# A change to a kernel

A Trainium2 kernel in Tile for eight cores. Each change is traced through the code before it is run; then its result is given, and at the end why.

## The inputs

From the reference program:

~~~python
D_MODEL = 1024
BATCH = 1
SEQ = 256
DEPTH = 1
POOL_WIDTH = 512
POOL_WINDOWS = (2, 4, 8, 16)
POOL_GROUPS = len(POOL_WINDOWS)
POOL_GROUP_WIDTH = POOL_WIDTH // POOL_GROUPS
N_HEADS = 8
HEAD_DIM = 64
ATTN_WIDTH = N_HEADS * HEAD_DIM
N_IDX_HEADS = 4
IDX_DIM = 64
IDX_SCALE = (IDX_DIM ** -0.5) * (N_IDX_HEADS ** -0.5)
ATTN_SCALE = HEAD_DIM ** -0.5
TOPK_MAX = 256
Q_BLOCK = 128
REL_BUCKETS = 32
REL_MAX_DIST = 128
N_BRANCHES = 2
N_EXPERTS = 32
TOP_K_EXPERTS = 4
D_FF = D_MODEL
SWIGLU_LIMIT = 7.0
SWIGLU_ALPHA = 1.702
RMS_EPS = 1e-5
NEG_BIG = -1e30
SPLIT_SIZES = (POOL_WIDTH, ATTN_WIDTH, ATTN_WIDTH, ATTN_WIDTH,
               N_IDX_HEADS * IDX_DIM, IDX_DIM, N_IDX_HEADS, N_BRANCHES * D_MODEL)
D_IN = sum(SPLIT_SIZES)
kernel_name = "hybrid_pool_dsa_gated_moe_block"
_drawn_inputs = setup_float32
def setup_float32(seed: int = 0) -> dict:
    key = jax.random.key(0)
    ks = jax.random.split(key, 20)
    f32 = jnp.float32
    nrm = lambda k, shape, sc: jax.random.normal(k, shape, f32) * sc
    return {
        "x": nrm(ks[0], (BATCH, SEQ, D_MODEL), 1.0),
        "mix_norm": 1.0 + nrm(ks[1], (DEPTH, D_MODEL), 0.02),
        "w_in": nrm(ks[2], (DEPTH, D_MODEL, D_IN), D_MODEL ** -0.5),
        "pool_w": nrm(ks[3], (DEPTH, POOL_GROUPS, POOL_GROUP_WIDTH, POOL_GROUP_WIDTH), POOL_GROUP_WIDTH ** -0.5),
        "pool_scale": 1.0 + nrm(ks[4], (DEPTH, POOL_WIDTH), 0.1),
        "w_branch_pool": nrm(ks[5], (DEPTH, POOL_WIDTH, D_MODEL), POOL_WIDTH ** -0.5),
        "w_branch_attn": nrm(ks[6], (DEPTH, ATTN_WIDTH, D_MODEL), ATTN_WIDTH ** -0.5),
        "rel_bias": nrm(ks[7], (REL_BUCKETS, N_HEADS), 0.5),
        "w_out": nrm(ks[8], (DEPTH, D_MODEL, D_MODEL), D_MODEL ** -0.5),
        "ffn_norm": 1.0 + nrm(ks[9], (DEPTH, D_MODEL), 0.02),
        "w_router": nrm(ks[10], (DEPTH, D_MODEL, N_EXPERTS), D_MODEL ** -0.5),
        "b_router": nrm(ks[11], (DEPTH, N_EXPERTS), 0.01),
        "w1": nrm(ks[12], (DEPTH, N_EXPERTS, D_MODEL, 2 * D_FF), D_MODEL ** -0.5),
        "b1": nrm(ks[13], (DEPTH, N_EXPERTS, 2 * D_FF), 0.01),
        "w2": nrm(ks[14], (DEPTH, N_EXPERTS, D_FF, D_MODEL), D_FF ** -0.5),
        "b2": nrm(ks[15], (DEPTH, N_EXPERTS, D_MODEL), 0.01),
        "final_norm": 1.0 + nrm(ks[16], (D_MODEL,), 0.02),
    }
def setup_float32(seed=0):
    import zlib
    import numpy as np
    out = dict(_drawn_inputs(seed))
    spreads = {}
    factors = {'b1': 8.0, 'b2': 8.0, 'final_norm': 2.854}
    for name, (base, spread) in spreads.items():
        noise = np.random.default_rng([zlib.crc32(name.encode()), seed]).standard_normal(out[name].shape)
        drawn = base * np.exp(spread * noise) if base else spread * noise
        out[name] = __import__('jax').numpy.asarray(drawn.astype(out[name].dtype))
    for name, factor in factors.items():
        out[name] = (out[name] * factor).astype(out[name].dtype)
    return out
def setup_inputs():
    return {k: jnp.asarray(v).astype(jnp.bfloat16) for k, v in setup_float32(0).items()}
~~~

## The kernel

This version passes the check below.

~~~python
import math
from contextlib import ExitStack, nullcontext
import numpy as np
import concourse.bass as bass
from concourse import mybir
from concourse.kernels.custom_comms import mesh
BF = mybir.dt.bfloat16
F16 = mybir.dt.float16
F32 = mybir.dt.float32
ALU = mybir.AluOpType
ACTF = mybir.ActivationFunctionType
AX = mybir.AxisListType
ALL = ("core_a", "core_b", "hbm")
GROUPS = [list(range(8))]
NEG = -1e30
SENT = -3e38
CAP = 64
NS = 56
EPS = 1e-5
NBUF = 56
NBUF2 = 8
INFLIGHT = 4
def input_shard_spec():
    return {
        "pool_w": (None, ("core_a", "core_b"), None, "hbm"),
        "pool_scale": (None, ALL),
        "w_branch_pool": (None, None, ALL),
        "w_branch_attn": (None, None, ALL),
        "rel_bias": (None, ALL),
        "w_out": (None, ALL, None),
        "w1": (None, ALL, None, None),
        "b1": (None, ALL, None),
        "w2": (None, ALL, None, None),
        "b2": (None, ALL, None),
    }
def _bucket(n):
    n = np.maximum(n, 0)
    nf = np.maximum(n, 1).astype(np.float32)
    large = 16 + (np.log(nf / np.float32(16)) / np.float32(math.log(128 / 16)) * np.float32(16)).astype(np.int32)
    return np.where(n < 16, n, np.minimum(large, 31))
def _onehot():
    import ml_dtypes
    bf = ml_dtypes.bfloat16
    dist = 255 - np.arange(512)
    onehot = np.zeros((32, 512), np.float32)
    onehot[_bucket(dist), np.arange(512)] = 1.0
    return onehot.astype(bf)
def kernel(tc, ins, outs):
    nc = tc.nc
    out = outs[0]
    onehot_d = nc.inline_tensor(_onehot(), name="c_onehot")
    skew_d = nc.dram_tensor("skew_scratch", [1, 512], BF)
    w_in = ins["w_in"][0]
    w_in_k = w_in.rearrange("(k p) c -> p k c", p=128)
    pid = nc.sync.partition_id()
    pid_v = nc.vector.partition_id()
    pid_g = nc.gpsimd.partition_id()
    pg = pid // 2
    streams = (f"s{i}" for i in range(16))
    es = ExitStack()
    sb = es.enter_context(tc.tile_pool(name="sb", bufs=1))
    wp = es.enter_context(tc.tile_pool(name="wp", bufs=NBUF))
    mm = ExitStack()
    ea = ExitStack()
    A = ea.enter_context(tc.tile_pool(name="A", bufs=1))
    ps = mm.enter_context(tc.tile_pool(name="ps", bufs=1, space=bass.MemoryType.PSUM))
    def psum(name, tag, shape, dt=F32):
        return ps.tile(shape, dt, name=name, tag=tag)
    ld = nc.sync.dma_start
    gg = A.tile([16, 128], BF, name="gg")
    nc.scalar.dma_start(gg[0:8, :], ins["mix_norm"][0].rearrange("(k p) -> k p", p=128))
    nc.scalar.dma_start(gg[8:16, :], ins["ffn_norm"][0].rearrange("(k p) -> k p", p=128))
    xt = A.tile([128, 2, 1024], BF, name="xt")
    for t in range(2):
        ld(xt[:, t, :], ins["x"][0, t * 128 : (t + 1) * 128, :])
    widx = A.tile([128, 8, 324], BF, name="widx")
    ld(widx[:], w_in_k[:, :, 2048:2372])
    relb = A.tile([32, 1], BF, name="relb")
    ld(relb[:], ins["rel_bias"][:, :])
    oneh = A.tile([32, 512], BF, name="oneh")
    ld(oneh[:], onehot_d[:, :])
    wqkv = A.tile([128, 8, 3, 64], BF, name="wqkv")
    for j in (0, 1):
        ld(wqkv[:, :, j, :], w_in_k[:, :, bass.ds(pid * 64 + (512 + 512 * j), 64)])
    ld(wqkv[:, :, 2, :], w_in_k[:, :, bass.ds(pid * 64 + 1536, 64)])
    psc = A.tile([128, 1], BF, name="psc")
    ld(psc[0:64, :], ins["pool_scale"][0].rearrange("(p o) -> p o", o=1))
    wpool = A.tile([128, 8, 128], BF, name="wpool")
    ld(wpool[:], w_in_k[:, :, bass.ds(pg * 128, 128)])
    gq = sb.tile([4, 2, 256], BF, name="gq")
    ld(gq[:, 0, :], ins["ffn_norm"][0].rearrange("(q f) -> q f", q=4))
    ld(gq[:, 1, :], ins["final_norm"][:].rearrange("(q f) -> q f", q=4))
    wgate = A.tile([128, 8, 2, 128], BF, name="wgate")
    ld(wgate[:, :, 0, :], w_in_k[:, :, bass.ds(pid * 128 + 2372, 128)])
    poolw = A.tile([128, 64], BF, name="poolw")
    ld(poolw[:], ins["pool_w"][0, 0])
    ld(wgate[:, :, 1, :], w_in_k[:, :, bass.ds(pid * 128 + 3396, 128)])
    br = sb.tile([1, 32], BF, name="br")
    ld(br[:], ins["b_router"][0:1, :])
    wbr = sb.tile([128, 2, 4, 128], BF, name="wbr")
    ld(wbr[:, 1], ins["w_branch_pool"][0].rearrange("(q b) d -> q b d", b=4))
    ld(wbr[:, 0], ins["w_branch_attn"][0].rearrange("(q b) d -> q b d", b=4))
    wout = sb.tile([128, 1024], BF, name="wout")
    ld(wout[:], ins["w_out"][0])
    wr = sb.tile([128, 8, 32], BF, name="wr")
    ld(wr[:], ins["w_router"][0].rearrange("(k p) e -> p k e", p=128))
    bb = sb.tile([128, 2048], BF, name="bb")
    b1s, b2s = bb[0:4, :], bb[32:36, 0:1024]
    ld(b1s, ins["b1"][0])
    ld(b2s, ins["b2"][0])
    last = []
    def load_piece(n, src):
        second = NBUF <= len(last) < NBUF + NBUF2
        t = (wp2[0] if second else wp).tile([128, 1024], BF, name="wch", tag="wch2" if second else "wch")
        view = t[:] if n is None else t[:, 0 : 256 * n].rearrange("p (j d) -> p j d", j=n)
        i_ = nc.sync.dma_start(view, src)
        if len(last) >= INFLIGHT:
            tc.add_manual_dep(
                i_.ins,
                last[-INFLIGHT].ins.name,
                mybir.DependencyInfo(mybir.DependencyClass.Sync, mybir.DependencyReason.DATA),
                reason="pace",
            )
        last.append(i_)
        return view
    wp2 = []
    w1c, w2c = [], []
    def load_expert(e, up_only=None):
        if up_only is not False:
            w1c.append(
                [[load_piece(None, ins["w1"][0, e, 128 * k : 128 * k + 128, 1024 * i : 1024 * i + 1024]) for k in range(8)] for i in range(2)]
            )
        if up_only:
            return
        w2v = ins["w2"][0, e].rearrange("(h f p) d -> h p f d", h=2, p=128)
        def w2_piece(qq, h, c):
            return load_piece(4, w2v[h][:, :, 512 * c + 256 * qq : 512 * c + 256 * qq + 256])
        def w2_half(qq, h, c):
            return [load_piece(2, w2v[h][:, 2 * i : 2 * i + 2, 512 * c + 256 * qq : 512 * c + 256 * qq + 256]) for i in range(2)]
        if e < 3:
            w2c.append([[[w2_piece(qq, h, c) for c in range(2)] for h in range(2)] for qq in range(2)])
        else:
            w2c.append([[[w2_piece(0, h, c) for c in range(2)] for h in range(2)], [[[w2_piece(1, h, c)] if h + c < 2 else w2_half(1, h, c) for h in range(2)] for c in range(2)]])
    mhalf = sb.tile([128, 2], F32, name="mhalf")
    nc.gpsimd.memset(mhalf[:], -0.5)
    identf = sb.tile([128, 128], F32, name="identf")
    nc.gpsimd.memset(identf[:], 1.0)
    nc.gpsimd.affine_select(identf[:], identf[:], [[-1, 128]], ALU.is_equal, 0.0, base=0, channel_multiplier=1)
    identb = A.tile([128, 128], BF, name="identb")
    identh = sb.tile([128, 128], F16, name="identh")
    nc.vector.tensor_copy(identb[:], identf[:])
    nc.vector.tensor_copy(identh[:], identf[:])
    cneg = A.tile([128, 2, 256], F32, name="cneg")
    nc.gpsimd.memset(cneg[:], 0.0)
    for t in range(2):
        nc.gpsimd.affine_select(cneg[:, t, :], cneg[:, t, :], [[-1, 256]], ALU.is_ge, NEG, base=128 * t, channel_multiplier=1)
    onesh = sb.tile([128, 128], F16, name="onesh")
    nc.gpsimd.memset(onesh[:], 1.0)
    utri = sb.tile([128, 128], F16, name="utri")
    nc.gpsimd.affine_select(utri[:], onesh[:], [[1, 128]], ALU.is_gt, 0.0, base=0, channel_multiplier=-1)
    iota = sb.tile([128, CAP], F32, name="iota")
    nc.gpsimd.iota(iota[:], [[1, CAP]], base=0, channel_multiplier=0, allow_small_or_imprecise_dtypes=True)
    eq = sb.tile([4, 2, 4, 16], BF, name="eq")
    nc.gpsimd.memset(eq[:], 1.0)
    nc.gpsimd.affine_select(eq[:], eq[:], [[0, 2], [-1, 4], [0, 16]], ALU.is_equal, 0.0, base=0, channel_multiplier=1)
    ones1 = sb.tile([1, 32], F32, name="ones1")
    nc.gpsimd.memset(ones1[:], 1.0)
    warm = A.tile([1, 1], F32, name="warm")
    nc.scalar.activation(warm[:], mhalf[0:1, 0:1], ACTF.Exp)
    def rsqrt(dst, src):
        n, w = src.shape
        nc.gpsimd.tensor_scalar(dst[:], src[:], EPS, None, ALU.add)
        nc.gpsimd.tensor_tensor(dst[:], dst[:], mhalf[0:n, 0:w], ALU.pow)
    PE = mybir.EngineType.PE
    order = ExitStack()
    order.enter_context(tc.manual_schedule(engines={PE}))
    dummy = A.tile([128, 256], BF, name="dummy")
    nc.vector.memset(dummy[:], 0.0)
    spin = psum("spin", "bk6", [128, 256])
    def keep_busy(n, dst):
        for _ in range(n):
            nc.tensor.matmul(dst, dummy[:, 0:128], dummy[:], start=True, stop=True, skip_group_check=True)
    keep_busy(14, spin[:])
    gT_ps = psum("gT_ps", "bk2", [128, 16], BF)
    nc.tensor.transpose(gT_ps[:], gg[:], identb[0:16, 0:16])
    gT = sb.tile([128, 16], F32, name="gT")
    nc.vector.tensor_copy(gT[:], gT_ps[:])
    xhi = A.tile([128, 8, 256], F16, name="xhi")
    xlo = A.tile([128, 8, 256], F16, name="xlo")
    ss = A.tile([128, 2], F32, name="ss")
    rstd = sb.tile([128, 2], F32, name="rstd")
    xgs = []
    for t in range(2):
        pT = psum(f"pT{t}", f"bk{t}", [128, 8, 128], BF)
        for k in range(8):
            nc.tensor.transpose(pT[:, k, :], xt[:, t, 128 * k : 128 * k + 128], identb[:])
        for h in range(2):
            sl = slice(4 * h, 4 * h + 4)
            xg = A.tile([128, 4, 128], F32, name=f"xg{t}{h}")
            nc.vector.tensor_tensor(xg[:], pT[:, sl], gT[:, 4 * h : 4 * h + 4].unsqueeze(2).to_broadcast([128, 4, 128]), ALU.mult)
            nc.scalar.copy(xhi[:, sl, 128 * t : 128 * t + 128], xg[:])
            xgs.append((t, h, sl, xg))
    keep_busy(14, spin[:])
    for t, h, sl, xg in xgs:
        hi = xhi[:, sl, 128 * t : 128 * t + 128]
        lo_i = (nc.gpsimd if h else nc.vector).tensor_tensor(xlo[:, sl, 128 * t : 128 * t + 128], xg[:], hi, ALU.subtract)
    def later(i_):
        tc.add_manual_dep(i_.ins, lo_i.ins.name, mybir.DependencyInfo(mybir.DependencyClass.Sync, mybir.DependencyReason.DATA), reason="after the index")
    for t in range(2):
        junk = A.tile([128, 1024], BF, name=f"junk{t}", tag="junk")
        nc.scalar.activation(junk[:], xt[:, t, :], ACTF.Square, scale=1.0 / 32, accum_out=ss[:, t : t + 1])
    rsqrt(rstd, ss)
    def proj(pst, w, src=None, first=True, last=True):
        src = xhi if src is None else src
        for k in range(8):
            for o, w_ in zip(pst, w):
                nc.tensor.matmul(o, w_(k), src[:, k, :], start=(first and k == 0), stop=(last and k == 7), skip_group_check=True)
    qi = A.tile([128, 2, 256], F32, name="qi")
    ki = A.tile([128, 256], F32, name="ki")
    pk = psum("pk", "bk3", [128, 256])
    pq = [psum(f"pq{h}", f"bk{4 + h}", [128, 256]) for h in range(2)]
    idx = [([pk[0:64, :], pk[64:128, :]], [lambda k: widx[:, k, 256:320]] * 2)]
    for h in range(2):
        idx.append(([pq[h][:]], [lambda k, h=h: widx[:, k, 128 * h : 128 * h + 128]]))
    for pst, w in idx:
        proj(pst, w, xhi, True, False)
    rr_ps = psum("rr_ps", "bk7", [128, 512])
    nc.tensor.matmul(rr_ps[0:1, :], relb[:], oneh[:], start=True, stop=True)
    for pst, w in idx:
        proj(pst, w, xlo, False, True)
    rbc_ps = psum("rbc_ps", "bk2", [128, 256])
    for t in range(2):
        nc.tensor.matmul(rbc_ps[:, 128 * t : 128 * t + 128], rstd[:, t : t + 1].to_broadcast([128, 128]), identf[:], start=True, stop=True)
    rbc = A.tile([128, 256], F32, name="rbc")
    nc.scalar.copy(rbc[:], rbc_ps[:])
    nc.vector.tensor_tensor(ki[:], pk[:], rbc[:], ALU.mult)
    for h in range(2):
        nc.scalar.copy(qi[:, h, :], pq[h][:])
    wi = A.tile([128, 2, 4], F32, name="wi")
    pw = psum("pwi", "bk6", [128, 2, 4])
    for t in range(2):
        for i, src in enumerate((xhi, xlo)):
            for k in range(8):
                nc.tensor.matmul(pw[:, t, :], src[:, k, 128 * t : 128 * t + 128], widx[:, k, 320:324], start=(i + k == 0), stop=(i == 1 and k == 7))
    nc.vector.tensor_copy(wi[:], pw[:])
    score = []
    for t in (1, 0):
        S = 128 * (t + 1)
        banks = [psum(f"sc{t}_{j}", f"bk{(0 if t else 2) + j}", [128, 2, 256]) for j in range(2)]
        for h in range(4):
            j, i = h % 2, h // 2
            nc.tensor.matmul(
                banks[j][:, i, 0:S],
                qi[64 * j : 64 * j + 64, i, 128 * t : 128 * t + 128],
                ki[64 * j : 64 * j + 64, 0:S],
                start=True,
                stop=True,
                skip_group_check=True,
            )
        acc = cneg[:, t, 0:S]
        for h in range(4):
            j, i = h % 2, h // 2
            r = A.tile([128, 256], F32, name=f"relu{t}{h}", tag=f"relu{h}")
            nc.scalar.activation(r[:, 0:S], banks[j][:, i, 0:S], ACTF.Relu)
            a = A.tile([128, 256], F32, name=f"acc{t}{h}", tag=f"acc{t}{h % 2}")
            nc.vector.scalar_tensor_tensor(a[:, 0:S], r[:, 0:S], wi[:, t, h : h + 1], acc, ALU.mult, ALU.add)
            acc = a[:, 0:S]
        score.append((t, S, acc))
    order.close()
    rr = A.tile([1, 512], BF, name="rr")
    nc.scalar.copy(rr[:], rr_ps[0:1, :])
    nc.gpsimd.dma_start(skew_d[:], rr[:])
    hank = A.tile([128, 2, 256], BF, name="hank")
    for t in range(2):
        whole = skew_d[:]
        nc.gpsimd.dma_start(hank[:, t, :], bass.AP(tensor=whole.tensor, offset=whole.offset + 128 - 128 * t, ap=[[1, 128], [1, 256]]))
    flip = A.tile([128, 128], BF, name="flip")
    nc.gpsimd.memset(flip[:], 1.0)
    nc.gpsimd.affine_select(flip[:], flip[:], [[1, 128]], ALU.is_equal, 0.0, base=-127, channel_multiplier=1)
    qT = A.tile([64, 256], F16, name="qT")
    kT = A.tile([64, 256], F16, name="kT")
    pqk = psum("pqk", "bk4", [128, 256])
    pk2 = psum("pk2", "bk5", [128, 256])
    proj([pqk[0:64, :]], [lambda k: wqkv[:, k, 0, :]])
    proj([pk2[0:64, :]], [lambda k: wqkv[:, k, 1, :]])
    nc.vector.scalar_tensor_tensor(qT[:], pqk[0:64, :], 0.125, rbc[0:64, :], ALU.mult, ALU.mult)
    nc.vector.tensor_tensor(kT[:], pk2[0:64, :], rbc[0:64, :], ALU.mult)
    v = A.tile([128, 2, 64], F16, name="v")
    u = A.tile([128, 2, 128], F16, name="u")
    for t in range(2):
        pt = psum(f"ptok{t}", f"bk{6 + t}", [128, 192])
        for k in range(8):
            nc.tensor.matmul(pt[:, 0:64], xhi[:, k, 128 * t : 128 * t + 128], wqkv[:, k, 2, :], start=(k == 0), stop=(k == 7), skip_group_check=True)
            nc.tensor.matmul(pt[:, 64:192], xhi[:, k, 128 * t : 128 * t + 128], wpool[:, k, :], start=False, stop=(k == 7), skip_group_check=True)
        nc.scalar.mul(v[:, t, :], pt[:, 0:64], rstd[:, t : t + 1])
        nc.scalar.mul(u[:, t, :], pt[:, 64:192], rstd[:, t : t + 1])
    sg = sb.tile([128, 2, 256], F32, name="sg")
    for b in range(2):
        p = psum(f"pg{b}", f"bk{6 + b}", [128, 256])
        proj([p[:]], [lambda k, b=b: wgate[:, k, b, :]])
        zg = A.tile([128, 256], F32, name=f"zg{b}")
        nc.vector.tensor_tensor(zg[:], p[:], rbc[:], ALU.mult)
        nc.scalar.activation(sg[:, b, :], zg[:], ACTF.Tanh, scale=0.5)
        nc.gpsimd.tensor_scalar(sg[:, b, :], sg[:, b, :], 0.5, 0.5, ALU.mult, ALU.add)
    b1_ps = psum("b1_ps", "bk4", [128, 16, 4], BF)
    for ff in range(16):
        nc.tensor.transpose(b1_ps[:, ff, :], b1s[:, 128 * ff : 128 * ff + 128], identb[0:4, 0:4])
    b1T = sb.tile([128, 16, 4], F32, name="b1T")
    nc.scalar.copy(b1T[:], b1_ps[:])
    own = A.tile([128, 2, 2, 16], BF, name="own")
    eq16 = sb.tile([128, 16], F32, name="eq16")
    nc.vector.reduce_sum(eq16[:], identf[:].rearrange("p (b j) -> p j b", j=16), axis=mybir.AxisListType.X)
    fold = sb.tile([128, 2, 2, 16], F16, name="fold")
    later(nc.gpsimd.memset(own[:], 0.0))
    later(nc.gpsimd.memset(fold[:], 0.0))
    for j in range(2):
        nc.gpsimd.tensor_copy(own[:, j, j, :], identf[:, bass.ds(pid_g * 16, 16)])
        nc.gpsimd.tensor_copy(fold[:, j, j, :], eq16[:])
    wtab = A.tile([128, 2, 4], F32, name="wtab")
    for i in range(4):
        later(nc.gpsimd.memset(wtab[:, 0, i : i + 1], float(2 << i)))
        later(nc.gpsimd.memset(wtab[:, 1, i : i + 1], 1.0 / (2 << i)))
    wv, wi_ = (wtab[:, i, bass.ds(pid_g // 2, 1)] for i in range(2))
    band = A.tile([128, 256], F32, name="band")
    later(nc.gpsimd.iota(band[:], [[1, 256]], base=0, channel_multiplier=-1, allow_small_or_imprecise_dtypes=True))
    nc.gpsimd.tensor_scalar(band[:], band[:], wv, wi_, ALU.is_lt, ALU.mult)
    nc.gpsimd.affine_select(band[:], band[:], [[1, 256]], ALU.is_ge, 0.0, base=0, channel_multiplier=-1)
    first = A.tile([128, 16], F32, name="first")
    later(nc.gpsimd.iota(first[:], [[1, 16]], base=1, channel_multiplier=0, allow_small_or_imprecise_dtypes=True))
    nc.vector.reciprocal(first[:], first[:])
    nc.gpsimd.tensor_scalar(first[:], first[:], wi_, wv, ALU.max, ALU.mult)
    nc.gpsimd.tensor_tensor(first[:], first[:], band[:, 0:16], ALU.mult)
    apool = A.tile([128, 3, 128], F16, name="apool")
    nc.gpsimd.tensor_tensor(apool[:, 2, :], band[:, 0:128], identf[:], ALU.subtract)
    nc.gpsimd.tensor_copy(apool[:, 1, :], band[:, 128:256])
    nc.gpsimd.tensor_copy(apool[:, 0, 16:128], apool[:, 2, 16:128])
    nc.gpsimd.tensor_tensor(apool[:, 0, 0:16], first[:], identf[:, 0:16], ALU.subtract)
    mine_p = sb.tile([64, 256], F16, name="mine_p")
    mine_a = sb.tile([64, 256], F16, name="mine_a")
    pp = psum("pp", "bk5", [128, 256])
    nc.tensor.matmul(pp[:], u[:, 0, :], apool[:, 0:2, :].rearrange("p a t -> p (a t)"), start=True, stop=False, skip_group_check=True)
    nc.tensor.matmul(pp[:, 128:256], u[:, 1, :], apool[:, 2, :], start=False, stop=True, skip_group_check=True)
    pooled = A.tile([128, 256], F16, name="pooled")
    nc.scalar.copy(pooled[:], pp[:])
    pm = psum("pm", "bk6", [128, 256])
    nc.tensor.matmul(pm[0:64, :], poolw[:], pooled[:], start=True, stop=True)
    pscf = A.tile([128, 1], F32, name="pscf")
    nc.gpsimd.tensor_copy(pscf[0:64, :], psc[0:64, :])
    nc.scalar.mul(mine_p[:], pm[0:64, :], pscf[0:64, 0:1])
    every = sb.tile([128, 2, 4, 256], F16, name="every")
    def exchange_channels(i, mine):
        mesh.tile_mesh_allgather_device(
            tc, every[:, i], mine[:], "R (a b) f -> S (R a) b f", sizes={"a": 16, "b": 4}, replica_groups=GROUPS, stream=next(streams)
        )
    exchange_channels(1, mine_p)
    ownv = own[:].rearrange("p j i m -> p j (i m)")
    foldv = fold[:].rearrange("p j i m -> p j (i m)")
    def fold_rows(pz, land, extra):
        for j in range(2):
            for t in range(2):
                for q2 in range(2):
                    m = 2 * t + q2
                    q = 2 * q2 + j
                    if land is None:
                        l, rows = ownv[:, j, :], extra[:, t, 256 * q : 256 * q + 256]
                    else:
                        l, rows = foldv[:, j, :], land[:, t, 256 * q : 256 * q + 256]
                    nc.tensor.matmul(
                        pz[32 * m : 32 * m + 32, :], l, rows, start=(land is None and j == 0), stop=(j == 1), skip_group_check=True, tile_position=(0, 32 * m)
                    )
    po_ = psum("pown", "bk5", [128, 256])
    fold_rows(po_, None, xt)
    xown = sb.tile([128, 256], F32, name="xown")
    nc.scalar.copy(xown[:], po_[:])
    lgb = []
    for t, S, _ in score:
        pl = psum(f"pl{t}", f"bk{7 if t else 4}", [128, 256])
        nc.tensor.matmul(pl[:, 0:S], qT[:, 128 * t : 128 * t + 128], kT[:, 0:S], start=True, stop=False)
        nc.tensor.matmul(pl[:, 0:S], flip[:], hank[:, t, 0:S], start=False, stop=True)
        l = A.tile([128, 256], F32, name=f"lgb{t}")
        nc.vector.tensor_tensor(l[:, 0:S], pl[:, 0:S], cneg[:, t, 0:S], ALU.add)
        lgb.append(l)
    for (t, S, work), l in zip(score, lgb):
        m8 = A.tile([128, 8], F32, name=f"m8_{t}")
        for r in range(8):
            nc.vector.max(m8[:], work)
            nc.vector.match_replace(work, m8[:], work, SENT)
        l2 = A.tile([128, 256], F32, name=f"l2_{t}", tag=f"relu{2 * t}")
        nc.vector.tensor_scalar(l2[:, 0:S], work, SENT, NEG, ALU.not_equal, ALU.mult)
        m = A.tile([128, 1], F32, name=f"m_{t}")
        l3 = A.tile([128, 256], F32, name=f"l3_{t}", tag=f"relu{2 * t + 1}")
        nc.vector.tensor_tensor_reduce(l3[:, 0:S], l2[:, 0:S], l[:, 0:S], 1.0, SENT, ALU.add, ALU.max, m[:])
        nc.vector.tensor_scalar(m[:], m[:], -1.0, None, ALU.mult)
        p = A.tile([128, 256], F16, name=f"p_{t}")
        den = A.tile([128, 1], F32, name=f"den_{t}")
        nc.scalar.activation(p[:, 0:S], l3[:, 0:S], ACTF.Exp, bias=m[:], accum_out=den[:])
        nc.vector.reciprocal(den[:], den[:])
        nc.vector.tensor_scalar(p[:, 0:S], p[:, 0:S], den[:], None, ALU.mult)
        pTp = psum(f"pTp{t}", f"bk{0 + t}", [128, 2, 128], F16)
        pTs = A.tile([128, 2, 128], F16, name=f"pTs{t}")
        for c in range(t + 1):
            nc.tensor.transpose(pTp[:, c, :], p[:, 128 * c : 128 * c + 128], identh[:])
        nc.scalar.copy(pTs[:, 0 : t + 1, :], pTp[:, 0 : t + 1, :])
        po = psum(f"po{t}", f"bk{2 + t}", [128, 128])
        for c in range(t + 1):
            nc.tensor.matmul(po[0:64, :], v[:, c, :], pTs[:, c, :], start=(c == 0), stop=(c == t))
        nc.scalar.copy(mine_a[:, 128 * t : 128 * t + 128], po[0:64, :])
    spin1 = psum("spin1", "bk7", [128, 256])
    for _ in range(18):
        nc.tensor.matmul(spin1[:], p[:, 0:128], hank[:, 0, :], start=True, stop=True, skip_group_check=True)
    exchange_channels(0, mine_a)
    ea.close()
    B = es.enter_context(tc.tile_pool(name="B", bufs=1, reuse_waits="tile"))
    wp2.append(es.enter_context(tc.tile_pool(name="wp2", bufs=NBUF2, reuse_waits="tile")))
    same = B.tile([128, 2, 128], F32, name="same")
    nc.gpsimd.memset(same[:], 0.0)
    for t in range(2):
        rows = slice(64 * t, 64 * t + 64)
        src = eq16[rows, :].unsqueeze(1).to_broadcast([64, 4, 16])
        nc.gpsimd.tensor_copy(same[rows, 0, rows].rearrange("p (q r) -> p q r", q=4), src)
        nc.gpsimd.tensor_copy(same[rows, 1, :].rearrange("p (b t r) -> p b t r", b=4, t=2)[:, :, t, :], src)
    gq_ps = psum("gq_ps", "bk6", [128, 2, 256])
    nc.tensor.matmul(gq_ps[:].rearrange("p a f -> p (a f)"), eq[:].rearrange("q t r p -> q (t r p)"), gq[:].rearrange("q a f -> q (a f)"), start=True, stop=True)
    gl = B.tile([128, 2, 256], F32, name="gl")
    nc.scalar.copy(gl[:], gq_ps[:])
    wrf = B.tile([128, 8, 32], F32, name="wrf")
    nc.gpsimd.tensor_copy(wrf[:], wr[:])
    brf = B.tile([1, 32], F32, name="brf")
    nc.gpsimd.tensor_copy(brf[:], br[:])
    brb_ps = psum("brb_ps", "bk7", [128, 32])
    nc.tensor.matmul(brb_ps[0:32, :], ones1[:], brf[:], start=True, stop=True)
    brb = B.tile([32, 32], F32, name="brb")
    nc.scalar.copy(brb[:], brb_ps[0:32, :])
    yp = psum("yp", "bk5", [128, 256])
    ya = psum("ya", "bk6", [128, 256])
    for i, y_ in ((1, yp), (0, ya)):
        for b in range(4):
            nc.tensor.matmul(y_[:], wbr[:, i, b, :], every[:, i, b, :], start=(b == 0), stop=(b == 3))
    m0 = B.tile([128, 256], F32, name="m0")
    m1 = B.tile([128, 256], F32, name="m1")
    mg = B.tile([128, 256], F16, name="mg")
    nc.vector.tensor_tensor(m0[:], yp[:], sg[:, 0, :], ALU.mult)
    part = B.tile([128, 2, 1024], F16, name="part", tag="part")
    for t in range(2):
        sl = slice(128 * t, 128 * t + 128)
        nc.vector.tensor_tensor(m1[:, sl], ya[:, sl], sg[:, 1, sl], ALU.mult)
        nc.vector.tensor_tensor(mg[:, sl], m0[:, sl], m1[:, sl], ALU.add)
        for d in range(2):
            po = psum(f"pw{t}{d}", f"bk{2 * t + d}", [128, 512])
            nc.tensor.matmul(po[:], mg[:, sl], wout[:, 512 * d : 512 * d + 512], start=True, stop=True)
            (nc.vector.tensor_copy if d else nc.scalar.copy)(part[:, t, 512 * d : 512 * d + 512], po[:])
    land = B.tile([128, 2, 1024], F16, name="land", tag="land")
    mesh.tile_mesh_alltoall_device(tc, land[:], part[:], "R (S p) t f -> S (R p) t f", sizes={"p": 16}, replica_groups=GROUPS, stream=next(streams))
    px = psum("px", "bk4", [128, 256])
    nc.tensor.matmul(px[:], identf[:], xown[:], start=True, stop=False, skip_group_check=True)
    fold_rows(px, land, None)
    x1 = B.tile([128, 256], F32, name="x1")
    nc.vector.tensor_copy(x1[:], px[:])
    jk = B.tile([128, 256], F32, name="jk")
    st = B.tile([128, 2], F32, name="st")
    nc.scalar.activation(jk[:], px[:], ACTF.Square, scale=1.0 / 32, accum_out=st[:, 0:1])
    def row_rstd(pst, st, name, n=2):
        for a in range(n):
            nc.tensor.matmul(pst[:, a : a + 1], same[:, a, :], st[:, 0:1], start=True, stop=True)
        r = B.tile([128, 2], F32, name=name)
        nc.vector.tensor_scalar(r[:, 0:n], pst[:, 0:n], EPS, None, ALU.add)
        nc.gpsimd.tensor_tensor(r[:, 0:n], r[:, 0:n], mhalf[:, 0:n], ALU.pow)
        return r
    r1 = row_rstd(psum("s1", "bk5", [128, 2]), st, "r1")
    hT_ps = psum("hT_ps", "bk6", [128, 2, 128])
    hT = B.tile([128, 4, 2, 2, 16], F32, name="hT")
    for c in range(2):
        nc.tensor.transpose(hT_ps[:, c, :], x1[:, 128 * c : 128 * c + 128], identf[:])
        nc.vector.tensor_tensor(
            hT[:, :, c].rearrange("p q t r -> p t q r"),
            hT_ps[:, c, :].rearrange("p (t q r) -> p t q r", t=2, q=4),
            gT[:, 8:16].rearrange("p (q c) -> p c q", c=2)[:, c].unsqueeze(1).unsqueeze(3).to_broadcast([128, 2, 4, 16]),
            ALU.mult,
        )
    rl = psum("rl", "bk7", [128, 32])
    for k in range(8):
        nc.tensor.matmul(rl[0:32, :], hT[:, k // 2, k % 2].rearrange("p t r -> p (t r)"), wrf[:, k, :], start=(k == 0), stop=(k == 7))
    h2 = B.tile([128, 256], F16, name="h2")
    nc.vector.scalar_tensor_tensor(h2[:], x1[:], r1[:, 0:1], gl[:, 0, :], ALU.mult, ALU.mult)
    hall = B.tile([128, 2, 1024], F16, name="hall", tag="hall")
    mesh.tile_mesh_allgather_device(
        tc, hall[:], h2[:], "R (t q p) f -> S (R p) t (q f)", sizes={"t": 2, "q": 4, "p": 16}, replica_groups=GROUPS, stream=next(streams)
    )
    lg = B.tile([32, 40], F32, name="lg")
    nc.gpsimd.memset(lg[:, 32:40], -2e38)
    nc.vector.scalar_tensor_tensor(lg[:, 0:32], rl[0:32, :], r1[0:32, 1:2], brb[:], ALU.mult, ALU.add)
    t8 = B.tile([32, 8], F32, name="t8")
    nc.vector.max(t8[:], lg[:, 0:32])
    ng = B.tile([32, 1], F32, name="ng")
    nc.vector.tensor_scalar(ng[:], t8[:, 0:1], -1.0, None, ALU.mult)
    ex = B.tile([32, 32], F32, name="ex")
    nc.scalar.activation(ex[:], lg[:, 0:32], ACTF.Exp, bias=ng[:])
    lg2 = B.tile([32, 40], F32, name="lg2")
    nc.vector.memset(t8[:, 4:8], -2e38)
    nc.vector.match_replace(lg2[:], t8[:], lg[:], SENT)
    es_ = B.tile([32, 1], F32, name="es")
    nc.vector.scalar_tensor_tensor(ex[:], lg2[:, 0:32], SENT, ex[:], ALU.is_equal, ALU.mult, accum_out=es_[:])
    nc.vector.reciprocal(es_[:], es_[:])
    cmb = B.tile([32, 32], F16, name="cmb")
    nc.vector.tensor_scalar(cmb[:], ex[:], es_[:], None, ALU.mult)
    call = B.tile([128, 2, 32], F16, name="call")
    mesh.tile_mesh_allgather_device(tc, call[:], cmb[:], "R (t p) e -> S (R p) t e", sizes={"t": 2}, replica_groups=GROUPS, stream=next(streams))
    spin2 = psum("spin2", "bk4", [128, 256])
    for _ in range(26):
        nc.tensor.matmul(spin2[:], h2[:, 0:128], h2[:], start=True, stop=True, skip_group_check=True)
    load_expert(0)
    load_expert(1)
    load_expert(2)
    load_expert(3)
    mm.close()
    pe = es.enter_context(tc.tile_pool(name="pe", bufs=1, space=bass.MemoryType.PSUM))
    comb = B.tile([128, 2, 4], F32, name="comb")
    nc.vector.tensor_copy(comb[:], call[:, :, bass.ds(pid_v * 4, 4)])
    half = B.tile([128, 2, 4], F32, name="half")
    nc.gpsimd.tensor_scalar(half[:], comb[:], 0.5, None, ALU.mult)
    mask = B.tile([128, 2, 4], F16, name="mask")
    nc.vector.tensor_scalar(mask[:], comb[:], 0.0, None, ALU.is_gt)
    ppos = pe.tile([128, 3, 4], F32, name="ppos", tag="pa0")
    nc.tensor.matmul(ppos[:, 0, :], utri[:], mask[:, 0, :], start=True, stop=True)
    nc.tensor.matmul(ppos[:, 1, :], onesh[:], mask[:, 0, :], start=True, stop=False)
    nc.tensor.matmul(ppos[:, 1, :], utri[:], mask[:, 1, :], start=False, stop=True)
    for t in range(2):
        nc.tensor.matmul(ppos[:, 2, :], onesh[:], mask[:, t, :], start=(t == 0), stop=(t == 1))
    pos = B.tile([128, 2, 4], F32, name="pos")
    nc.vector.scalar_tensor_tensor(pos[:], ppos[:, 0:2, :], 1.0, mask[:], ALU.add, ALU.mult)
    nc.vector.tensor_scalar(pos[:], pos[:], -1.0, None, ALU.add)
    cnt = B.tile([1, 4], F32, name="cnt")
    nc.scalar.copy(cnt[:], ppos[0:1, 2, :])
    P = B.tile([128, 2, 4, NS], F16, name="P")
    PG = B.tile([128, 2, 4, 2, CAP], F16, name="PG")
    nc.gpsimd.memset(PG[:, :, :, :, NS:].rearrange("p t e c s -> p (t e c) s"), 0.0)
    for t in range(2):
        nc.vector.tensor_tensor(
            P[:, t],
            iota[:, 0:NS].unsqueeze(1).to_broadcast([128, 4, NS]),
            pos[:, t, :].unsqueeze(2).to_broadcast([128, 4, NS]),
            ALU.is_equal,
        )
        for c in range(2):
            nc.gpsimd.tensor_tensor(PG[:, t, :, c, 0:NS], P[:, t], half[:, t, :].unsqueeze(2).to_broadcast([128, 4, NS]), ALU.mult)
    hsel = B.tile([128, 8, 4 * NS], F16, name="hsel")
    dtags = ("y0", "y1", "pa1", "pa0")
    for d2 in range(4):
        ph = pe.tile([128, 2, 256], F32, name=f"ph{d2}", tag=dtags[d2])[:, :, 0 : 4 * NS]
        for i in range(2):
            d = 2 * d2 + i
            for t in range(2):
                nc.tensor.matmul(
                    ph[:, i, :], hall[:, t, 128 * d : 128 * d + 128], P[:, t].rearrange("p e s -> p (e s)"), start=(t == 0), stop=(t == 1)
                )
        (nc.scalar.copy if d2 % 2 else nc.vector.tensor_copy)(hsel[:, 2 * d2 : 2 * d2 + 2, :], ph)
    gs, acts = {}, {}
    def project(e, i):
        p_ = pe.tile([128, 8, 64], F32, name=f"pa{e}{i}", tag=f"pa{i}")[:, :, 0:NS]
        for k in range(8):
            for f in range(8):
                nc.tensor.matmul(
                    p_[:, f, :], w1c[e][i][k][:, 128 * f : 128 * f + 128], hsel[:, k, NS * e : NS * e + NS], start=(k == 0 and f == 0), stop=(k == 7), skip_group_check=True
                )
        return p_
    def act_tile(name, n, tag, bufs):
        a_ = B.tile([128, n, CAP], BF, name=name, tag=tag, bufs=bufs)
        nc.gpsimd.memset(a_[:, :, NS:], 0.0)
        return a_
    def activate(e, i, p_):
        x = B.tile([128, 8, NS], F32, name=f"x{e}{i}", tag=f"up{i}")
        if e == 3 and i == 1:
            for h in range(2):
                fs = slice(4 * h, 4 * h + 4)
                nc.vector.tensor_tensor(x[:, fs, :], p_[:, fs, :], bias1(e, i)[:, fs, :], ALU.add)
                up(acts[e, h][:, :, 0:NS], x[:, fs, :], gs[e][:, fs, :])
            return
        nc.vector.tensor_tensor(x[:], p_[:], bias1(e, i), ALU.add)
        if i == 0:
            gs[e] = B.tile([128, 8, NS], F32, name=f"gs{e}", tag="gs", bufs=2)
            gate(gs[e][:], x[:])
        else:
            acts[e] = act_tile(f"act{e}", 8, "act", 2)
            up(acts[e][:, :, 0:NS], x[:], gs[e][:])
    def up_or_gate(e, i):
        activate(e, i, project(e, i))
    def gate(dst, x):
        th = B.tile([128, 512], F32, name="th", tag="th")
        th = th[0 : x.shape[0], 0 : math.prod(x.shape[1:])]
        if len(x.shape) == 3:
            th = th.rearrange("p (f s) -> p f s", s=x.shape[2])
        nc.vector.tensor_scalar(x, x, 7.0, None, ALU.min)
        nc.scalar.activation(th, x, ACTF.Tanh, scale=0.851)
        nc.vector.scalar_tensor_tensor(dst, th, 1.0, x, ALU.add, ALU.mult)
    def up(dst, x, g):
        nc.vector.tensor_scalar(x, x, 7.0, -7.0, ALU.min, ALU.max)
        nc.vector.scalar_tensor_tensor(dst, x, 1.0, g, ALU.add, ALU.mult)
    def bias1(e, i):
        return b1T[:, 8 * i : 8 * i + 8, e].unsqueeze(2).to_broadcast([128, 8, NS])
    def extra_pass(e, posx):
        Px = B.tile([128, 2, 64], F16, name="Px")
        PGx = B.tile([128, 2, 64], F16, name="PGx")
        for t in range(2):
            nc.vector.tensor_scalar(Px[:, t, :], iota[:], posx[:, t, bass.ds(e, 1)], None, ALU.is_equal)
            nc.vector.tensor_scalar(PGx[:, t, :], Px[:, t, :], half[:, t, bass.ds(e, 1)], None, ALU.mult)
        hx = pe.tile([128, 8, 64], F32, name="hx", tag="y0")
        for d in range(8):
            for t in range(2):
                nc.tensor.matmul(hx[:, d, :], hall[:, t, 128 * d : 128 * d + 128], Px[:, t, :], start=(t == 0), stop=(t == 1))
        hs = B.tile([128, 8, 64], F16, name="hs", tag="hs")
        nc.vector.tensor_copy(hs[:], hx[:])
        gx = pe.tile([64, 256], F16, name="gx", tag="y1")
        for t in range(2):
            nc.tensor.transpose(gx[:, 128 * t : 128 * t + 128], PGx[:, t], identh[:])
        Gx = B.tile([64, 256], F16, name="Gx")
        nc.vector.tensor_copy(Gx[:], gx[:])
        def piece(src, name):
            x = B.tile([128, 1024], BF, name=name, tag="wx", bufs=2)
            nc.gpsimd.dma_start(x[:], src)
            return x
        b1x = B.tile([64, 2048], BF, name="b1x", tag="part")
        nc.gpsimd.dma_start(b1x[:], ins["b1"][0, bass.ds(e, 1), :].to_broadcast([64, 2048]))
        gsx = B.tile([64, 1024], F32, name="gsx", tag="land")
        ax = B.tile([64, 1024], F16, name="ax", tag="ax")
        for i in range(2):
            px_ = [pe.tile([64, 512], F32, name=f"px{i}{j}", tag=f"y{j}") for j in range(2)]
            for k in range(8):
                w = piece(ins["w1"][0, bass.ds(e, 1), 128 * k : 128 * k + 128, 1024 * i : 1024 * i + 1024].rearrange("a p f -> (a p) f"), f"wx{i}{k}")
                for j in range(2):
                    nc.tensor.matmul(px_[j][:], hs[:, k, :], w[:, 512 * j : 512 * j + 512], start=(k == 0), stop=(k == 7))
            for j in range(2):
                sl = slice(512 * j, 512 * j + 512)
                x = B.tile([64, 512], F32, name=f"xx{i}{j}", tag="xx")
                nc.vector.tensor_tensor(x[0:64, :], px_[j][:], b1x[:, 1024 * i + 512 * j : 1024 * i + 512 * j + 512], ALU.add)
                if i == 0:
                    gate(gsx[:, sl], x[0:64, :])
                else:
                    up(ax[:, sl], x[0:64, :], gsx[:, sl])
        at = pe.tile([128, 8, 64], F16, name="at", tag="y0")
        for f in range(8):
            nc.tensor.transpose(at[:, f, :], ax[:, 128 * f : 128 * f + 128], identh[0:64, 0:64])
        aT = B.tile([128, 8, 64], F16, name="aT", tag="hs")
        nc.vector.tensor_copy(aT[:], at[:])
        yx = [pe.tile([64, 512], F32, name=f"yx{c}", tag=f"y{1 - c}") for c in range(2)]
        for f in range(8):
            w = piece(ins["w2"][0, bass.ds(e, 1), 128 * f : 128 * f + 128, :].rearrange("a p f -> (a p) f"), f"wy{f}")
            for c in range(2):
                nc.tensor.matmul(yx[c][:], aT[:, f, :], w[:, 512 * c : 512 * c + 512], start=(f == 0), stop=(f == 7))
        ys = B.tile([64, 2, 512], F16, name="ys", tag="ax")
        for c in range(2):
            nc.scalar.copy(ys[:, c, :], yx[c][:])
            for t in range(2):
                nc.tensor.matmul(acc[t][c][:], Gx[:, 128 * t : 128 * t + 128], ys[:, c, :], start=False, stop=False, skip_group_check=True)
    def combine(qq, py, e):
        y = B.tile([128, 256], F16, name=f"y{qq}{e}", tag="ysb", bufs=2)
        nc.scalar.copy(y[:], py[:])
        for t in range(2):
            for c in range(2):
                nc.tensor.matmul(
                    acc[t][c][:, 256 * qq : 256 * qq + 256],
                    G[64 * c : 64 * c + 64, e, 128 * t : 128 * t + 128],
                    y[64 * c : 64 * c + 64, :],
                    start=False,
                    stop=e == 3,
                    skip_group_check=True,
                )
    def down_pair(e, qq, h, py, act):
        for f in range(4):
            for c in range(2):
                nc.tensor.matmul(
                    py[64 * c : 64 * c + 64, :], act[:, f, :], w2c[e][qq][h][c][:, f, :], start=(h + f == 0), stop=(h == 1 and f == 3), skip_group_check=True
                )
    def down(e):
        for qq in range(2):
            py = pe.tile([128, 256], F32, name=f"py{e}{qq}", tag=f"y{qq}")
            for h in range(2):
                down_pair(e, qq, h, py, acts[e][:, 4 * h : 4 * h + 4, :])
            combine(qq, py, e)
    up_or_gate(0, 0)
    G = B.tile([128, 4, 256], F16, name="G")
    cTt = B.tile([128, 256], F16, name="cT")
    cT = cTt[32:36, :]
    for t in range(2):
        pgt = pe.tile([128, 4, 128], F16, name=f"pgt{t}", tag=f"y{t}")
        for e in range(4):
            nc.tensor.transpose(pgt[:, e, :], PG[:, t, e].rearrange("p c s -> p (c s)"), identh[:])
        nc.vector.tensor_copy(G[:, :, 128 * t : 128 * t + 128], pgt[:])
    more = B.tile([1, 4], F32, name="more")
    most = B.tile([1, 1], F32, name="most")
    nc.vector.reduce_max(most[:], cnt[:], axis=mybir.AxisListType.X)
    for i in range(4):
        nc.gpsimd.tensor_scalar(more[:, i : i + 1], most[:], float(NS + CAP * i), None, ALU.is_gt)
    nc.gpsimd.tensor_tensor(more[:, 0:2], more[:, 0:2], more[:, 2:4], ALU.add)
    nc.gpsimd.tensor_tensor(more[:, 0:1], more[:, 0:1], more[:, 1:2], ALU.add)
    morei = B.tile([1, 1], mybir.dt.int32, name="morei")
    nc.gpsimd.tensor_copy(morei[:], more[:, 0:1])
    combh = B.tile([128, 2, 4], F16, name="combh")
    nc.gpsimd.tensor_copy(combh[:], comb[:])
    pctt = pe.tile([128, 256], F16, name="pct", tag="y1")
    pct = pctt[32:36, :]
    for t in range(2):
        nc.tensor.transpose(pct[:, 128 * t : 128 * t + 128], combh[:, t, :], identh[:])
    nc.scalar.copy(cT, pct)
    acc = [[pe.tile([128, 512], F32, name=f"acc{t}{c}", tag=f"o{2 * t + c}") for c in range(2)] for t in range(2)]
    for t in range(2):
        for c in range(2):
            nc.tensor.matmul(acc[t][c][:], cT[:, 128 * t : 128 * t + 128], b2s[:, 512 * c : 512 * c + 512], start=True, stop=False, skip_group_check=True)
    up_or_gate(0, 1)
    for e in range(3):
        up_or_gate(e + 1, 0)
        down(e)
        if e < 2:
            up_or_gate(e + 1, 1)
    passes = nc.values_load_multi_w_load_instructions(morei[0:1, 0:1], min_val=0, max_val=4, skip_runtime_bounds_check_because="a sum of four comparisons")[1][0]
    order = ExitStack()
    order.enter_context(tc.manual_schedule(engines={PE}))
    last_up = project(3, 1)
    pz = pe.tile([128, 256], F32, name="pz", tag="pa0")
    nc.tensor.matmul(pz[:], identf[:], x1[:], start=True, stop=False, skip_group_check=True)
    spin3 = pe.tile([128, 256], F32, name="spin3", tag="y1")
    def keep_busy(n, dst):
        for _ in range(n):
            nc.tensor.matmul(dst, hsel[:, 0, 0:128], hsel[:, 1, :], start=True, stop=True, skip_group_check=True)
    keep_busy(5, spin3[:, 0 : 4 * NS])
    acts[3, 0], acts[3, 1] = (act_tile(f"act3{h}", 4, f"act3{h}", 1) for h in range(2))
    with tc.If(passes > 0):
        posx = B.tile([128, 2, 4], F32, name="posx")
        nc.vector.tensor_scalar(posx[:], pos[:], float(CAP - NS), None, ALU.add)
        with tc.For_i(0, passes):
            nc.vector.tensor_scalar(posx[:], posx[:], -float(CAP), None, ALU.add)
            with tc.For_i(0, 4) as e_:
                extra_pass(e_, posx)
    mo = B.tile([128, 2, 2, 2, 256], F16, name="mo", tag="part")
    land2 = B.tile([128, 2, 2, 2, 256], F16, name="land2", tag="land")
    order.enter_context(tc.manual_schedule(engines={mybir.EngineType.Activation, mybir.EngineType.DVE}))
    activate(3, 1, last_up)
    eps = B.tile([128, 1], F32, name="eps")
    nc.gpsimd.memset(eps[:], EPS)
    root = B.tile([128, 1], F32, name="root")
    nc.scalar.activation(root[:], acts[3, 1][:, 0, 0:1], ACTF.Sqrt, bias=eps[:], scale=0.0)
    def send(qq, cs):
        for t in range(2):
            for c in cs:
                (nc.vector.tensor_copy if (c if len(cs) > 1 else 1 - t) else nc.scalar.copy)(mo[:, qq, t, c, :], acc[t][c][:, 256 * qq : 256 * qq + 256])
        sl = slice(cs[0], cs[-1] + 1)
        mesh.tile_mesh_alltoall_device(
            tc,
            land2[:, qq, :, sl, :].rearrange("p t c f -> p t (c f)") if len(cs) > 1 else land2[:, qq, :, cs[0], :],
            mo[:, qq, :, sl, :].rearrange("p t c f -> p t (c f)") if len(cs) > 1 else mo[:, qq, :, cs[0], :],
            "R (S p) t f -> S (R p) t f",
            sizes={"p": 16},
            replica_groups=GROUPS,
            stream=next(streams),
        )
    def w_solo(c, h, f):
        pieces = w2c[3][1][c][h]
        return pieces[f * len(pieces) // 4][:, f % (4 // len(pieces)), :]
    def down_solo(c, ends, py):
        for f in range(4):
            for h in range(2):
                if f < ends[h]:
                    nc.tensor.matmul(
                        py[64 * h : 64 * h + 64, :], acts[3, h][:, f, :], w_solo(c, h, f), start=(f == 0), stop=(f == ends[h] - 1), skip_group_check=True
                    )
    def spread():
        for t in range(2):
            for f in range(2):
                nc.tensor.matmul(acc[t][1][:, 256:512], ga[:, f, 128 * t : 128 * t + 128], w_solo(1, 1, 2 + f), start=False, stop=False, skip_group_check=True)
    def combine_solo(c, y):
        for t in range(2):
            nc.tensor.matmul(acc[t][c][:, 256:512], G[:, 3, 128 * t : 128 * t + 128], y[:], start=False, stop=True, skip_group_check=True)
    acT = B.tile([64, 2, 128], F16, name="acT")
    ga = B.tile([128, 2, 256], F16, name="ga")
    py = pe.tile([128, 256], F32, name="py30", tag="y0")
    pga = pe.tile([128, 2, 256], F32, name="pga", tag="y1")
    ptr = pe.tile([64, 2, 128], F32, name="ptr", tag="pa1")
    down_pair(3, 0, 0, py, acts[3, 0])
    down_pair(3, 0, 1, py, acts[3, 1])
    for f in range(2):
        nc.tensor.matmul(ptr[:, f, :], acts[3, 1][:, 2 + f, :], identh[:], start=(f == 0), stop=(f == 1), skip_group_check=True)
    keep_busy(2, pga[:, 0, 0 : 4 * NS])
    nc.vector.tensor_copy(acT[:], ptr[:])
    combine(0, py, 3)
    for f in range(2):
        nc.tensor.matmul(pga[:, f, :], acT[:, f, :], G[0:64, 3, :], start=(f == 0), stop=(f == 1), skip_group_check=True)
    send(0, (0, 1))
    pyc = [pe.tile([128, 256], F32, name=f"py31{c}", tag="y0" if c else "pa1") for c in range(2)]
    ysc = [B.tile([128, 256], F16, name=f"ys{c}", tag="ysb", bufs=2) for c in range(2)]
    nc.vector.tensor_copy(ga[:], pga[:])
    down_solo(0, (4, 4), pyc[0])
    nc.scalar.copy(ysc[0][:], pyc[0][:])
    down_solo(1, (4, 2), pyc[1])
    nc.scalar.copy(ysc[1][:], pyc[1][:])
    combine_solo(0, ysc[0])
    send(1, (0,))
    spread()
    combine_solo(1, ysc[1])
    send(1, (1,))
    keep_busy(2, pyc[0][:, 0 : 4 * NS])
    def fold_in(qq, c):
        for t in range(2):
            m = 2 * t + c
            nc.tensor.matmul(
                pz[32 * m : 32 * m + 32, :], foldv[:, qq, :], land2[:, qq, t, c, :], start=False, stop=(qq == 1), skip_group_check=True, tile_position=(0, 32 * m)
            )
    fold_in(0, 0)
    fold_in(0, 1)
    fold_in(1, 0)
    keep_busy(1, pyc[0][:, 0 : 4 * NS])
    fold_in(1, 1)
    st2 = B.tile([128, 2], F32, name="st2")
    nc.scalar.activation(jk[:], pz[:], ACTF.Square, scale=1.0 / 32, accum_out=st2[:, 0:1])
    zg = B.tile([128, 256], F32, name="zg")
    nc.vector.tensor_tensor(zg[:], pz[:], gl[:, 1, :], ALU.mult)
    ps2 = pe.tile([128, 2], F32, name="s2", tag="y0")
    nc.tensor.matmul(ps2[:, 0:1], same[:, 0, :], st2[:, 0:1], start=True, stop=True)
    nc.scalar.activation(root[:], ps2[:, 0:1], ACTF.Sqrt, bias=eps[:])
    fo = B.tile([128, 256], BF, name="fo")
    nc.vector.reciprocal(root[:], root[:])
    nc.vector.tensor_scalar(fo[:], zg[:], root[:], None, ALU.mult)
    order.close()
    fall = B.tile([128, 2, 1024], BF, name="fall", tag="hall")
    for i in range(4):
        t, sl = i // 2, slice(512 * (i % 2), 512 * (i % 2) + 512)
        mesh.tile_mesh_allgather_device(
            tc, fall[:, t, sl], fo[32 * i : 32 * i + 32, :], "R (q p) f -> S (R p) (q f)", sizes={"q": 2, "p": 16}, replica_groups=GROUPS, stream=next(streams)
        )
        (nc.scalar if i % 2 else nc.sync).dma_start(out[0, 128 * t : 128 * t + 128, sl], fall[:, t, sl])
    es.close()
~~~

## The check

Each version is built for the chip and then run in the instruction-level simulator with its race detector on. The run must end, and the outputs must be finite and agree with the reference within bounds. A version can fail by a data race, a semaphore race, a deadlock, NaN or inf, wrong values, a read of memory that it has not written, or a refusal by the build. The simulator fills memory that was never written with NaN and refuses most reads of bytes that still belong to an earlier tile. Tile gives a tile its slot at its first write; tiles of one tag take their slots in the order in which the code first writes them, while other ready work may be reordered; a deadlock over slots is found when the kernel is built.

## Change 1, to the kernel above

~~~diff
--- before.py
+++ after.py
@@ -557,10 +557,16 @@
     gs, acts = {}, {}
     def project(e, i):
         p_ = pe.tile([128, 8, 64], F32, name=f"pa{e}{i}", tag=f"pa{i}")[:, :, 0:NS]
+        last = e == 3 and i == 1
+        if last:
+            for f in range(8):
+                nc.tensor.matmul(
+                    p_[:, f, :], b1s[:, 1024 + 128 * f : 1152 + 128 * f], identb[0:4, 3:4].to_broadcast([4, NS]), start=(f == 0), stop=False, skip_group_check=True
+                )
         for k in range(8):
             for f in range(8):
                 nc.tensor.matmul(
-                    p_[:, f, :], w1c[e][i][k][:, 128 * f : 128 * f + 128], hsel[:, k, NS * e : NS * e + NS], start=(k == 0 and f == 0), stop=(k == 7), skip_group_check=True
+                    p_[:, f, :], w1c[e][i][k][:, 128 * f : 128 * f + 128], hsel[:, k, NS * e : NS * e + NS], start=(k == 0 and f == 0 and not last), stop=(k == 7), skip_group_check=True
                 )
         return p_
     def act_tile(name, n, tag, bufs):
@@ -572,8 +578,7 @@
         if e == 3 and i == 1:
             for h in range(2):
                 fs = slice(4 * h, 4 * h + 4)
-                nc.vector.tensor_tensor(x[:, fs, :], p_[:, fs, :], bias1(e, i)[:, fs, :], ALU.add)
-                up(acts[e, h][:, :, 0:NS], x[:, fs, :], gs[e][:, fs, :])
+                up(acts[e, h][:, :, 0:NS], x[:, fs, :], gs[e][:, fs, :], p_[:, fs, :])
             return
         nc.vector.tensor_tensor(x[:], p_[:], bias1(e, i), ALU.add)
         if i == 0:
@@ -592,8 +597,8 @@
         nc.vector.tensor_scalar(x, x, 7.0, None, ALU.min)
         nc.scalar.activation(th, x, ACTF.Tanh, scale=0.851)
         nc.vector.scalar_tensor_tensor(dst, th, 1.0, x, ALU.add, ALU.mult)
-    def up(dst, x, g):
-        nc.vector.tensor_scalar(x, x, 7.0, -7.0, ALU.min, ALU.max)
+    def up(dst, x, g, src=None):
+        nc.vector.tensor_scalar(x, x if src is None else src, 7.0, -7.0, ALU.min, ALU.max)
         nc.vector.scalar_tensor_tensor(dst, x, 1.0, g, ALU.add, ALU.mult)
     def bias1(e, i):
         return b1T[:, 8 * i : 8 * i + 8, e].unsqueeze(2).to_broadcast([128, 8, NS])
@@ -723,6 +728,7 @@
             nc.tensor.matmul(dst, hsel[:, 0, 0:128], hsel[:, 1, :], start=True, stop=True, skip_group_check=True)
     keep_busy(5, spin3[:, 0 : 4 * NS])
     acts[3, 0], acts[3, 1] = (act_tile(f"act3{h}", 4, f"act3{h}", 1) for h in range(2))
+    activate(3, 1, last_up)
     with tc.If(passes > 0):
         posx = B.tile([128, 2, 4], F32, name="posx")
         nc.vector.tensor_scalar(posx[:], pos[:], float(CAP - NS), None, ALU.add)
@@ -733,11 +739,10 @@
     mo = B.tile([128, 2, 2, 2, 256], F16, name="mo", tag="part")
     land2 = B.tile([128, 2, 2, 2, 256], F16, name="land2", tag="land")
     order.enter_context(tc.manual_schedule(engines={mybir.EngineType.Activation, mybir.EngineType.DVE}))
-    activate(3, 1, last_up)
     eps = B.tile([128, 1], F32, name="eps")
     nc.gpsimd.memset(eps[:], EPS)
     root = B.tile([128, 1], F32, name="root")
-    nc.scalar.activation(root[:], acts[3, 1][:, 0, 0:1], ACTF.Sqrt, bias=eps[:], scale=0.0)
+    nc.scalar.activation(root[:], acts[3, 1][:, 0, 0:1], ACTF.Abs_reciprocal_sqrt, bias=eps[:], scale=0.0)
     def send(qq, cs):
         for t in range(2):
             for c in cs:
@@ -814,10 +819,9 @@
     nc.vector.tensor_tensor(zg[:], pz[:], gl[:, 1, :], ALU.mult)
     ps2 = pe.tile([128, 2], F32, name="s2", tag="y0")
     nc.tensor.matmul(ps2[:, 0:1], same[:, 0, :], st2[:, 0:1], start=True, stop=True)
-    nc.scalar.activation(root[:], ps2[:, 0:1], ACTF.Sqrt, bias=eps[:])
+    nc.scalar.activation(root[:], ps2[:, 0:1], ACTF.Abs_reciprocal_sqrt, bias=eps[:])
     fo = B.tile([128, 256], BF, name="fo")
-    nc.vector.reciprocal(root[:], root[:])
-    nc.vector.tensor_scalar(fo[:], zg[:], root[:], None, ALU.mult)
+    nc.scalar.activation(fo[:], zg[:], ACTF.Copy, scale=root[:])
     order.close()
     fall = B.tile([128, 2, 1024], BF, name="fall", tag="hall")
     for i in range(4):
~~~

### Trace

1. Hunks in order.
 - `project`: for (3,1), eight new matmuls into PSUM tag `pa1`, with stationary `b1s[:, 1024 + 128 * f : ...]` and moving `identb[0:4, 3:4].to_broadcast([4, NS])`. The start flag moves to the bias f=0.
 - `activate`: the bias add for (3,1) goes, and `p_` is passed to `up`.
 - `up`: new optional `src`.
 - `activate(3, 1, last_up)` moves above `tc.If`, out of the Activation/DVE manual order.
 - The warm-up ACTIVATE uses `Abs_reciprocal_sqrt`.
 - The tail drops the DVE reciprocal and multiply; `fo` is written by a ScalarE Copy with `scale=root[:]`.

2. Bias arithmetic. `b1s` is `bb[0:4, :]`, four expert rows of 2048. Moving column 3 of the identity is one at partition 3 and zero at partitions 0 to 2. The contraction over K=4 gives `b1[3, 1024+128f+p]` at each of 56 columns. For f=0 the slice is 1024:1152, for f=4 it is 1536:1664, and for f=7 it is 1920:2048, the row's end. This matches `b1T[:, 8 + f, 3]`. Both operands are bf16 and start at partition 0. `bb` is in `sb`, which lives to `es.close()`.

3. PSUM flags. The `pa1` tile is 8 x 64 x 4 = 2048 bytes, exactly one bank. Bias f=0 has start=True and clears the written bits of that bank. Biases f=1 to 7 have start=False, find clear bits and overwrite. Weight matmul k=0, f=0 now has start=False, since `not last` is false, and adds. k=7 stops each group. The Trainium skill says that start clears a whole bank and that a later write without it adds where the bit is set; the sum is therefore bias plus product.

4. Is `identb` still live at the new read? It is made by `identb = A.tile([128, 128], BF, name="identb")`, and `A = ea.enter_context(...)`. After `exchange_channels(0, mine_a)` stands `ea.close()`. The bias matmuls come from `last_up = project(3, 1)`, far below that. The earlier readers of `identb` (the `gg`, `xt` and `b1_ps` transposes) all precede the close. `identf` and `identh` are in `sb`, but `identb` is not. The new read therefore reaches into a closed pool.

5. What sits on those bytes? B is entered directly after the close, above `wp`, where A stood. Per-partition sizes in A, in code order and padded to 32 bytes: gg 256, xt 4096 (4352), widx 5184 (9536), relb 32, oneh 1024 (10592), wqkv 3072 (13664), psc 32, wpool 2048 (15744), wgate 4096 (19840), poolw 128 (19968). `identb` would be at 19968 to 20224.
 In B: same 1024, gl 2048, wrf 1024 (4096), brf and brb 256 (4352), m0 and m1 2048 (6400), mg 512, part 4096 (11008), land 4096 (15104), x1 and jk 2048 (17152), st and r1 64, hT 1024 (18240), h2 512 (18752), hall 4096 (22848). Laid out in this order, `hall` covers `identb`. Exact placement is not printed, but B continues with hsel, P, PG and the expert tiles well past 20 KiB, so some B tile takes those bytes.

6. Who waits for whom? A tile's release depends on all its accessors, and a tile that reuses the bytes waits for that release; B says `reuse_waits="tile"`. The accessors of `identb` now include the eight bias matmuls. These write `pa1`, a tag with one slot. Its users include `ph2`, then `project(0,1)`, `project(1,1)`, `project(2,1)`, then `project(3,1)`. The bias matmuls can only run when `project(2,1)` has been evacuated by `activate(2,1)`. `project(2,1)` reads `hsel`, which is made from `hall`. `hall` needs the bytes of `identb`, so it waits for the release, which waits for the bias matmuls. That is a cycle.

7. Does the cycle depend on `hall` being the overlapping tile? Almost any early B tile serves: `part`, `land`, `x1`, `h2`, `mask`, `P` and `hsel` all stand before `hsel` or `project(2,1)`. Only a tile used solely in the tail, such as `fo` or `posx`, would leave the chain open. The sums in step 5 do not put such a tile there.

8. Were the release instead taken at the close regardless of later readers, the matmul would read bytes of `hall`, written since; that would be a stale or refused read rather than a stall. The rule that release depends on all accessors favours the stall. A direct refusal to touch a tile of a closed pool is not shown by any printed line.

9. `up` with `src`. `nc.vector.tensor_scalar(x, src, 7.0, -7.0, ...)` has one PSUM input and an fp32 SBUF output, which is legal. For h=0 it writes `x[:, 0:4]`, for h=1 `x[:, 4:8]`, before the product reads them. `gate` is unchanged, and `extra_pass` calls `up` without `src`, as does `activate` for e<3. Nothing lost.

10. The moved `activate`. `acts[3, 0]` and `acts[3, 1]` are created the line before; `gs[3]` comes from `up_or_gate(3, 0)` in the loop at e=2. It only reads `pa1`; `pz` uses `pa0` and `spin3` uses `y1`. The `extra_pass` tiles use tags `part`, `land`, `hs`, `ax`, `wx`, `xx`, `th`, the default tags `Px`, `PGx`, `Gx` and, in PSUM, `y0` and `y1`, none held by `activate(3,1)`.

11. Tail. The warm-up reads acts times scale 0.0 plus eps, finite. The second gives 1/sqrt(ms + 1e-5) into `root`, and Copy multiplies `zg` by the per-partition `root`: the same value as reciprocal of the root then multiply. The Trainium skill warns of accuracy for `Rsqrt` and does not say how accurate this function is. One rounding to bf16 follows, so a small error would be hidden.

12. Weighing. The arithmetic and the tail hold. The first fault is the late read of `identb` after `ea.close()`, which by the release rule closes a waiting cycle through the B tile on its bytes, and is met when the build schedules the kernel, before any value exists. A stale read or a plain refusal are the lesser possibilities. The forecast is a deadlock.

Verdict before the run: it deadlocks (chance of passing: 4 in 100).

### Result

The version deadlocked.

~~~text
concourse.bass_interp.DeadlockException: Deadlock detected!
Tile ya_737 (needed by I-742, InstMatmult from kernel.py::438) is waiting for a slot of tag 'bk6' of pool 'ps' (bufs=1); all of that tag's slots are held by gq_ps_724.
If the tiles on a line above must be live at the same time, raise bufs= for their tag or give some of them another tag.
Core 0, ins I-711, BassTilePoolBoundary (release boundary of pool A) from kernel.py::412 deadlocked waiting for instruction I-1810, InstMatmult from kernel.py::563 to complete in instruction I-711
Core 0, ins I-711, BassTilePoolBoundary (release boundary of pool A) from kernel.py::412 deadlocked waiting for instruction I-1811, InstMatmult from kernel.py::563 to complete in instruction I-711
Core 0, ins I-711, BassTilePoolBoundary (release boundary of pool A) from kernels/tile_own_40656f
~~~

## Trying a fix

Steps 4 and 6 found it. Pool A's boundary I-711 waits for I-1810 and I-1811, bias matmuls reading `identb` at line 563; `gq_ps_724` likely holds `bk6` because `gl` lies in B. The third boundary line is cut. The unit column needs a live tile: `identh`, in `sb`.

~~~diff
--- before.py
+++ after.py
@@ -562,5 +562,5 @@
             for f in range(8):
                 nc.tensor.matmul(
-                    p_[:, f, :], b1s[:, 1024 + 128 * f : 1152 + 128 * f], identb[0:4, 3:4].to_broadcast([4, NS]), start=(f == 0), stop=False, skip_group_check=True
+                    p_[:, f, :], b1s[:, 1024 + 128 * f : 1152 + 128 * f], identh[0:4, 3:4].to_broadcast([4, NS]), start=(f == 0), stop=False, skip_group_check=True
                 )
         for k in range(8):
~~~

`identh` holds the same exact ones and zeros on partitions 0 to 3 and lives until `es.close()`, so pool A no longer waits for `project(3, 1)`. Mixing bf16 stationary with fp16 moving already occurs in the `w1c` and `hsel` matmuls. No space is added. What remains is what the stall hid: `Abs_reciprocal_sqrt` in the simulator, its accuracy, and the zero-step moving operand. These leave a moderate risk. Chance of passing: 85 in 100.

The patched version passed the check.

The patched version passed, which confirms that replacing the `identb` read was enough and that `identh` serves as the moving operand. It does not measure the accuracy of `Abs_reciprocal_sqrt` apart from the output bounds, and it was not run on a chip. The patch cures the fault for the check, adds no order, and gives up no part of the change. No other new read of an `A` tile is printed after the close.

## Why change 1 failed

The rule that decides the case is that a release depends on all accessors of the tile, as step 6 says; it comes from how Tile generates releases, and the failing run bears it out. Before the change, the last reader of `identb` was the `b1_ps` transpose, written above `ea.close()`, so the close waited for nothing that needed space from `B`.

On a chip. The build stops while the instructions are being ordered, so no program exists and nothing reaches a chip.

The trace in hindsight. The forecast of a deadlock was right. Step 4 decided it, with the release rule of step 6.

Steps 5 to 7 looked for the one `B` tile on `identb`'s bytes, in a layout that the code does not print. The message puts the wait at the boundary of the whole pool, and shows `ya` already without a slot, well before `hall` in the code. By step 5's own layout `gl` does not touch the bytes of `identb`, yet `gq_ps`, which only the copy into `gl` reads, still held its slot. It is therefore likely that steps 6 and 7 were wrong to make the wait depend on which `B` tile covers `identb`, and that step 7's exception for a tile used solely in the tail does not hold.

The first result settles step 8: a wait, not a stale read or a refusal. The values of steps 2, 3 and 11 were first run in the patched version, whose outputs agree with the reference within bounds. That run tests them together, not one by one.

To carry over. When a change adds a late read of an old tile, find the pool that made it and where that pool closes: a reader written after the close can make the release wait on work that itself needs the freed space.
